# A change to a kernel

A Trainium2 kernel in raw Bass. Each change is traced through the code before it is run; then its result is given, and at the end why.

## The inputs

From the reference program:

~~~python
D_MODEL = 1024
BATCH = 1
SEQ = 512
DEPTH = 1
MIX_WIDTH = D_MODEL
CONV_WIDTH = MIX_WIDTH // 2
CONV_HEADS = 8
POOL_WIDTH = MIX_WIDTH - CONV_WIDTH
CONV_K = 3
POOL_WINDOWS = (2, 4, 8, 16)
N_POOL_GROUPS = len(POOL_WINDOWS)
POOL_GROUP = POOL_WIDTH // N_POOL_GROUPS
IN_COLS = 3 * CONV_WIDTH + POOL_WIDTH
N_EXPERTS = 16
N_EXPERT_GROUPS = 4
EXPERTS_PER_GROUP = N_EXPERTS // N_EXPERT_GROUPS
TOP_K = 2
D_EXPERT = D_MODEL // 2
EPS = 1e-6
kernel_name = "hybrid_conv_pool_grouped_moe_block"
_drawn_inputs = setup_inputs
def setup_inputs(seed: int = 0) -> dict:
    key = jax.random.key(seed)
    ks = jax.random.split(key, 20)
    f32 = jnp.float32
    d = D_MODEL
    nrm = lambda k, shape, sc: jax.random.normal(k, shape, f32) * sc
    return {
        "x": nrm(ks[0], (BATCH, SEQ, d), 1.0),
        "c": nrm(ks[1], (BATCH, d), 1.0),
        "w_in": nrm(ks[2], (DEPTH, d, IN_COLS), d ** -0.5),
        "conv_w": nrm(ks[3], (DEPTH, CONV_K, CONV_WIDTH), CONV_K ** -0.5),
        "pool_w": nrm(ks[4], (DEPTH, N_POOL_GROUPS, POOL_GROUP, POOL_GROUP), POOL_GROUP ** -0.5),
        "pool_scale": 1.0 + nrm(ks[5], (DEPTH, POOL_WIDTH), 0.1),
        "w_out": nrm(ks[6], (DEPTH, MIX_WIDTH, d), MIX_WIDTH ** -0.5),
        "norm1_g": 1.0 + nrm(ks[7], (DEPTH, d), 0.05),
        "norm2_g": 1.0 + nrm(ks[8], (DEPTH, d), 0.05),
        "w_ada": nrm(ks[9], (DEPTH, d, 6 * d), 0.5 * d ** -0.5),
        "b_ada": nrm(ks[10], (DEPTH, 6 * d), 0.02),
        "w_router": nrm(ks[11], (d, N_EXPERTS), d ** -0.5),
        "router_bias": nrm(ks[12], (N_EXPERTS,), 0.01),
        "w_gate_up": nrm(ks[13], (DEPTH, N_EXPERTS, d, 2 * D_EXPERT), d ** -0.5),
        "w_down": nrm(ks[14], (DEPTH, N_EXPERTS, D_EXPERT, d), D_EXPERT ** -0.5),
        "final_g": 1.0 + nrm(ks[15], (d,), 0.05),
    }
def setup_inputs(seed=0):
    import zlib
    import numpy as np
    out = dict(_drawn_inputs(seed))
    spreads = {}
    factors = {}
    for name, (base, spread) in spreads.items():
        noise = np.random.default_rng([zlib.crc32(name.encode()), seed]).standard_normal(out[name].shape)
        drawn = base * np.exp(spread * noise) if base else spread * noise
        out[name] = __import__('jax').numpy.asarray(drawn.astype(out[name].dtype))
    for name, factor in factors.items():
        out[name] = (out[name] * factor).astype(out[name].dtype)
    return out
~~~

## The kernel

This version passes the check below. Parts that the changes do not touch are left out, as marked.

~~~python
from contextlib import ExitStack
# ... lines 2 to 7 stand in the diff
ALU = mybir.AluOpType
ACT = mybir.ActivationFunctionType
AX_X = mybir.AxisListType.X
P = 128
EPS = 1e-6
BIG = 1e30
def hybrid_block(nc, x, c, w_in, conv_w, pool_w, pool_scale, w_out, norm1_g, norm2_g,
                 w_ada, b_ada, w_router, router_bias, w_gate_up, w_down, final_g, out):
    T, D = x.shape[1], x.shape[2]
    NT, KD = T // P, D // P
    CW = conv_w.shape[2]
    NC = CW // P
    NG = pool_w.shape[1]
    WINDOWS = [2 << g for g in range(NG)]
    PAD = WINDOWS[-1]
    TAPS = conv_w.shape[1]
    E = w_router.shape[1]
    GRP = 4
    EG = E // GRP
    F = w_down.shape[2]
    KF = F // P
    HALF = D // 2
    PIECE = 4 * D
# ... lines 31 to 33 left out
    with ctx:
        def sb(name, shape, dt=F32):
            return ctx.enter_context(nc.sbuf_tensor(name, shape, dt))
        def sem(name):
# ... lines 38 to 46 stand in the diff
        scale2_bc = sb("scale2_bc", [P, D])
        shift2_bc = sb("shift2_bc", [P, D])
        mixbuf = sb("mixbuf", [P, 4 * (PAD + T)])
        ident = sb("ident", [P, P])
        ones = sb("ones", [P, P])
        before = sb("before", [P, P], BF16)
# ... lines 53 to 56 left out
        mod1 = sb("mod1", [P, 2, KD])
# ... lines 58 to 69 left out
        vpad, sum_a, sum_b, gpad = (mixbuf[:, i * (PAD + T):(i + 1) * (PAD + T)] for i in range(4))
        route = [mixbuf[:, i * NT * E:(i + 1) * NT * E] for i in range(22)]
        tail = mixbuf[:, 22 * NT * E:]
        combine = tail[:, 0:2 * NT].rearrange("p (i t) -> p i t", i=2)
# ... lines 74 to 96 stand in the diff
        res = [ring_flat[:, (2 * NT + t) * D:(2 * NT + t + 1) * D] for t in range(NT)]
        h2_dram = nc.dram_tensor("h2_rows", [T, D], F32)
        y_dram = nc.dram_tensor("y_rows", [MAIN + MOST_OVER * P, D], F32)
        prm_in, wr_in, bias_in, poolw_in, norm2_in, final_in = (
            sem(n) for n in ("prm_in", "wr_in", "bias_in", "poolw_in", "norm2_in", "final_in"))
        ada1_in = [sem(f"ada1_in{i}") for i in range(8)]
# ... lines 103 to 109 stand in the diff
        prmT_pe, prmT_ok, cact_ok, ada_ok, acc_used = (
# ... lines 111 to 124 stand in the diff
        icnt_ok, filled = sem("icnt_ok"), sem("filled")
# ... lines 126 to 133 stand in the diff
                                       "hid", "hidT_pe", "hidT", "y_pe", "y"))
        o_gathered, o_stored, o_order, o_seen = (sem("over_" + n) for n in ("gathered", "stored", "order", "seen"))
        all_rows, fin_rstd, fin_stat, fin_sq, fin_root, res_ok, out_in = (
            sem(n) for n in ("all_rows", "fin_rstd", "fin_stat", "fin_sq", "fin_root", "res_ok", "out_in"))
        tok_in = [sem(f"tok_in{t}") for t in range(NT)]
        tiles = [("v", g) for g in range(NG)] + [(m, i) for i in range(NC) for m in ("C", "h", "B")]
        GROUP = {"B": 0, "C": 1, "h": 2, "v": 3}
        WSLOT = {"v": 4, "C": 5, "h": 0, "B": 1}
        WORDER = ["v", "C", "h", "B"]
        n_act = n_dve = 0
        freed = []
        for m, _ in tiles:
            if m in ("v", "C"):
                n_act += 1
                freed.append((act_ev, n_act))
# ... lines 149 to 160 stand in the diff
                src = w_ada[0, half * 4 * P:(half * 4 + 4) * P, j * D:(j + 1) * D].rearrange("(k p) n -> p k n", p=P)
                for q in range(0, 4, ks):
                    sp.dma_start(ring_k[to][:, q:q + ks, :], src[:, q:q + ks, :]).then_inc(signals[q // ks], 16)
            ada(0, 0, 0, ada1_in[0:2], 2)
            sp.dma_start(x_sb[:, :, :], x[0].rearrange("(t p) d -> p t d", p=P)).then_inc(x_in, 16)
# ... lines 166 to 168 left out
            for n, m in enumerate(WORDER):
                if m == "h":
                    sp.wait_ge(ada_ok, 4)
                if m == "B":
                    sp.wait_ge(ada_ok, 8)
# ... lines 174 to 193 stand in the diff
            def down(e, to):
                src = w_down[0, bass.ds(e, 1)]
# ... lines 196 to 217 stand in the diff
            with sp.Fori(LOOP, E - 1, 2) as e:
                refill(e, 0)
                refill(e + 1, 3)
            refill(E - 1, 0)
            sp.wait_ge(y_pe, E - 2)
            down(E - 1, 5)
            sp.wait_ge(over_ok, 1)
            n_over = sp.value_load(over_n[0:1, 0:1], min_val=0, max_val=MOST_OVER)
            sp.wait_ge(y_pe, E)
            with sp.If(n_over > 0):
                with sp.Fori(0, n_over) as o:
                    sp.wait_ge(o_pick, o + 1)
                    sp.sem_inc(o_seen, 1)
# ... lines 231 to 241 left out
        def _(pool):
# ... lines 243 to 264 left out
            iota(desc[:], [[-1, GRP]], GRP, 0).then_inc(const_ok, 1)
            iota(tok_id[:, :, 0], [[0, NT]], 0, 1).then_inc(const_ok, 1)
            iota(tok_id[:, :, 1], [[P, NT]], 0, 0).then_inc(const_ok, 1)
            for j in range(2, 6):
                pool.wait_ge(*((acc_used, j - 1) if j < 4 else (bc_pe, j - 3)))
                nc.gpsimd.memset(acc[:, j % 2, :], 0.0).then_inc(acc_zero, 1)
                pool.wait_ge(acc_zero, j + 1)
# ... lines 272 to 279 stand in the diff
            for e in range(2):
                pool.wait_ge(idx_ok, 1)
                gather(idx_main[:, e:e + 1], xg[e], gathered[e])
            for e in range(E):
                if e + 2 < E:
                    if (e + 2) % GRP == 0:
                        pool.wait_ge(idx_ok, (e + 2) // GRP + 1)
                    pool.wait_ge(sel_pe, e + 1)
                    gather(idx_main[:, e + 2:e + 3], xg[e % 2], gathered[e % 2])
                pool.wait_ge(y_ok, 2 * (e + 1))
                pool.dma_start(y_dram[e * P:(e + 1) * P, :], y_sb[e % 2]).then_inc(stored[e % 2], 16)
# ... lines 291 to 309 left out
        def _(act):
            rows = 2 * KD
# ... lines 312 to 315 left out
            act.dma_start(prm[rows + TAPS * NC:32, :], pool_scale.rearrange("l (i p) -> (l i) p", p=P)).then_inc(prm_in, 16)
            act.dma_start(pool_w_sb, pool_w[0].rearrange("g c d -> c g d")).then_inc(poolw_in, 16)
            act.dma_start(wr[:, :, :], w_router.rearrange("(k p) e -> p k e", p=P)).then_inc(wr_in, 16)
            act.dma_start(bias_bc[:, :], router_bias.rearrange("(a e) -> a e", a=1).to_broadcast([P, E])).then_inc(bias_in, 16)
            act.dma_start(scale2_bc[:, :], norm2_g.to_broadcast([P, D])).then_inc(norm2_in, 16)
            act.wait_ge(prmT_ok, 1)
            nc.scalar.activation(c_act[:], prmT[:, 0:KD], ACT.Silu).then_inc(cact_ok, 1)
# ... lines 323 to 328 left out
            act.wait_ge(rstd_ok, 1)
            act.wait_ge(sq_ok, NT)
# ... lines 331 to 347 stand in the diff
                        act.wait_ge(pooled_ok, i)
                    nc.scalar.activation(vpad[:, PAD:], bank[n % 4][:], ACT.Copy).then_inc(act_ev, 1)
                if m == "C":
                    if i == 0:
# ... lines 352 to 361 stand in the diff
                                         scale=prmT[:, o:o + 1]).then_inc(pool_ev, 1)
                j = REDUCE_AFTER.get(n)
                if j in (2, 3):
                    act.wait_ge(bc_pe, j - 1)
# ... lines 366 to 371 stand in the diff
                act.wait_ge(ms2_ok, t + 1)
                nc.scalar.activation(stat[:, 1, t:t + 1], stat[:, 3, t:t + 1], ACT.Sqrt).then_inc(root2_ok, 1)
                act.wait_ge(rstd2_ok, t + 1)
                act.wait_ge(sq2_ok, t + 1)
                nc.scalar.activation(h2[t], x_sb[:, t, :], ACT.Copy, scale=stat[:, 2, t:t + 1]).then_inc(xn2_ok, 1)
                if t == NT - 1:
                    act.wait_ge(gate2_pe, 1)
                    for h in range(2):
                        nc.scalar.activation(gate_bc[:, h * HALF:(h + 1) * HALF], bank[h][:], ACT.Copy).then_inc(gate2_ok, 1)
                act.wait_ge(h2T_pe, t + 1)
                if t >= 1:
                    act.wait_ge(logit_pe, t)
                for h in range(2):
# ... lines 385 to 426 stand in the diff
                nc.scalar.activation(res[t], x_sb[:, t, :], ACT.Square, accum_out=stat[:, 0, t:t + 1]).then_inc(fin_sq, 1)
                act.wait_ge(fin_stat, t + 1)
                nc.scalar.activation(stat[:, 1, t:t + 1], stat[:, 3, t:t + 1], ACT.Sqrt).then_inc(fin_root, 1)
        @block.vector
        def _(dve):
# ... lines 432 to 437 left out
            def mean_square(cols, signal):
                V.tensor_scalar(stat[:, 3, cols], stat[:, 0, cols], 1.0 / D, EPS, ALU.mult, ALU.add).then_inc(signal, 1)
# ... lines 440 to 449 left out
            def ada(j, k):
                n = 8 * j + k
                if j < 2:
                    dve.wait_ge(ada1_in[n // 2], 16)
                else:
                    dve.wait_ge(ada2_in[(n - 16) // 4], 16)
                if k == 0:
                    dve.wait_ge(brow_in[j], 16)
                if n:
                    dve.wait_ge(ada_ok, n)
                V.scalar_tensor_tensor(out=acc[:, j % 2, :], in0=ring_k[ADA_SLOTS[j][k // 4]][:, k % 4, :],
                                       scalar=c_act[:, k:k + 1], in1=acc[:, j % 2, :],
                                       op0=ALU.mult, op1=ALU.add).then_inc(ada_ok, 1)
# ... lines 463 to 477 left out
            V.tensor_copy(mod1[:, 0, :], bank[7][:, 0:KD]).then_inc(mod1_ok, 1)
# ... lines 479 to 491 stand in the diff
                    for s in range(i + 1):
# ... lines 493 to 496 left out
                    o = yT[:, NC + i, :]
                    link(V.tensor_tensor(o[:, 0:win], src[:, PAD:PAD + win], icnt[:, 0:win], ALU.mult))
                    link(V.tensor_tensor(o[:, 0:win], o[:, 0:win], vpad[:, PAD:PAD + win], ALU.subtract))
# ... lines 500 to 506 stand in the diff
                    dve.wait_ge(dve_ev, 2 * i + 1)
                    tap = lambda k: prmT[:, 2 * KD + k * NC + i:2 * KD + k * NC + i + 1]
                    link(V.tensor_scalar(sum_b[:, 0:T], gpad[:, 0:T], tap(0), None, ALU.mult))
                    for k in range(1, TAPS):
# ... lines 511 to 522 stand in the diff
                    for h in range(2):
# ... lines 524 to 535 stand in the diff
                    link(V.tensor_tensor(h2[t][:, cols], bank[2 * (t % 2) + h][:], gate_bc[:, cols], ALU.mult))
                V.tensor_tensor(x_sb[:, t, :], x_sb[:, t, :], h2[t], ALU.add).then_inc(x2_ok, 1)
                one = slice(t, t + 1)
# ... lines 539 to 542 left out
                inverse_root(one, t + 1, rstd2_ok)
# ... lines 544 to 549 stand in the diff
                return ap.rearrange("p (t g j) -> p t g j", t=NT, g=EG)
            def mid(ap):
                return ap.unsqueeze(2).to_broadcast([P, NT, EG, GRP])
            def last(ap):
# ... lines 554 to 594 left out
            low, high = rows4(11), rows4(11, n1)
# ... lines 596 to 627 left out
            def read_numbers(b):
                dve.wait_ge(idx_pe, b + 1)
                mine = slice(b * GRP, (b + 1) * GRP)
                V.tensor_copy(idx_main[:, mine], bank[7][:, mine]).then_inc(idx_ok, 1)
# ... lines 632 to 637 stand in the diff
            read_numbers(2)
# ... lines 639 to 655 left out
            for i, m in enumerate((m_low, m_high)):
                tt(route[20], m, slot, ALU.mult)
                link(V.tensor_reduce(over_rel[:, i, :], te(route[20]), AX_X, ALU.add))
            V.tensor_copy(slot_u[:], over_rel[:]).then_inc(slots_ok, 1)
            dve.wait_ge(slots_ok, 1)
# ... lines 661 to 666 stand in the diff
            def rows(e, i, free):
                if free is not None:
                    dve.wait_ge(stored[i], free)
                dve.wait_ge(y_pe, e + 1)
                for h in range(2):
# ... lines 672 to 689 stand in the diff
            n_over = dve.value_load(over_n[0:1, 0:1], min_val=0, max_val=MOST_OVER)
            for i in range(2):
                dve.wait_ge(stored[i], 16 * (E // 2))
            with dve.If(n_over > 0):
                with dve.Fori(0, n_over) as o:
# ... lines 695 to 713 left out
                    for h in range(2):
                        cols = slice(h * HALF, (h + 1) * HALF)
# ... lines 716 to 739 left out
        def _(pe):
            mm = nc.tensor.matmul
# ... lines 742 to 746 left out
            for k in range(KD):
                for t in range(NT):
                    last = nc.tensor.transpose(bank[k][:, t * P:(t + 1) * P],
# ... lines 750 to 753 left out
            for j in range(2):
                pe.wait_ge(ada_ok, 8 * (j + 1))
                for k in range(KD):
                    last = mm(bank[7][:, j * KD + k:j * KD + k + 1], acc[:, j, k * P:(k + 1) * P], ones[:, 0:1],
                              start=True, stop=True)
                last.then_inc(acc_used, 1)
            def pool_map(g):
# ... lines 761 to 765 left out
                mm(bank[4 + g % 2][:], pool_w_sb[:, g, :], yT[:, NC + g, :], start=True, stop=True).then_inc(pool_pe, 1)
            def spread(j, b, signal):
                pe.wait_ge(ada_ok, 8 * (j + 1))
# ... lines 769 to 785 stand in the diff
                    j = REDUCE_AFTER[n]
# ... lines 787 to 789 left out
            def logits(t):
                pe.wait_ge(h2_ok, t + 1)
                for k in range(KD):
                    last = nc.tensor.transpose(bank[4 + k // 4][:, (k % 4) * P:(k % 4 + 1) * P],
                                               h2[t][:, k * P:(k + 1) * P], ident[:])
                last.then_inc(h2T_pe, 1)
                pe.wait_ge(h2T_ok, 2 * t + 2)
# ... lines 797 to 803 stand in the diff
            for t in range(NT):
                if t >= 2:
                    pe.wait_ge(x2_ok, t - 1)
# ... lines 807 to 813 stand in the diff
                if t >= 1:
# ... lines 815 to 821 left out
            for t in range(NT + 1):
                for q in range(min(t + 1, NT)):
                    last = mm(bank[7][:, t * E:(t + 1) * E], before[:] if q == t else ones_h[:], mask[:, q, :],
                              start=q == 0, stop=q == min(t, NT - 1))
            last.then_inc(rank_pe, 1)
            def sel(e, i, value):
                pe.wait_ge(gathered[i], value)
                for k in range(KD):
                    last = nc.tensor.transpose(bank[5 + k // 4][:, (k % 4) * P:(k % 4 + 1) * P],
                                               xg[i][:, k * P:(k + 1) * P], ident[:])
                last.then_inc(sel_pe, 1)
            for b in range(E // GRP):
                pe.wait_ge(hot_ok, b + 1)
                pe.wait_ge(*((rank_ev, 2) if b == 0 else (idx_ok, b)))
                for e in range(b * GRP, (b + 1) * GRP):
                    for t in range(NT):
                        for i in range(2):
# ... lines 839 to 854 stand in the diff
                        last = mm(bank[2 + h][:], hidT[:, k, :], ring_k[slot][:, k, h * HALF:(h + 1) * HALF],
                                  start=k == 0, stop=k == KF - 1)
                return last
            def hidden(e):
                pe.wait_ge(hid_ok, e + 1)
                for k in range(KF):
                    last = nc.tensor.transpose(bank[4][:, k * P:(k + 1) * P], hid[:, k * P:(k + 1) * P], ident[:])
                last.then_inc(hidT_pe, 1)
            def down_rows(e, slot, value):
                pe.wait_ge(slot_in[slot], value)
                pe.wait_ge(hidT_ok, e + 1)
# ... lines 866 to 887 stand in the diff
            expert(2, False)
            with pe.Fori(LOOP, E - 1, 2) as e:
                expert(e, True)
                expert(e + 1, False)
            expert(E - 1, True)
            pe.wait_ge(y_ok, 2 * E - 2)
# ... lines 894 to 896 left out
            with pe.If(n_over > 0):
                with pe.Fori(0, n_over) as o:
                    pe.wait_ge(o_order, STEPS_OVER * o + 2 * NT + 2)
                    for t in range(NT):
                        for i in range(2):
                            last = mm(bank[7][:, 0:1], over_hot[:, t, :], tok_id[:, t, i:i + 1],
                                      start=t == 0 and i == 0, stop=t == NT - 1 and i == 1)
                    last.then_inc(o_idx_pe, 1)
                    pe.wait_ge(o_gathered, 16 * o + 16)
                    for k in range(KD):
                        last = nc.tensor.transpose(bank[5 + k // 4][:, (k % 4) * P:(k % 4 + 1) * P],
                                                   xg[0][:, k * P:(k + 1) * P], ident[:])
# ... lines 909 to 915 stand in the diff
                    last.then_inc(o_hidT_pe, 1)
# ... lines 917 to 938 left out
~~~

## The check

Each version is built for the chip and then run in the instruction-level simulator with its race detector on. The run must end, and the outputs must be finite and agree with the reference within bounds. A version can fail by a data race, a semaphore race, a deadlock, NaN or inf, wrong values, a read of memory that it has not written, or a refusal by the build. The simulator fills memory that was never written with NaN and refuses most reads of bytes that still belong to an earlier tile. The race detector takes semaphore waits and drains, with what follows from them, as order. Queue order serves between TensorE's matmuls and transposes, except in the row-tile case below; on another engine it does not order a compute instruction's write after an earlier compute instruction's read, whatever the distance. It also counts as data races, when nothing orders them, two engines on one PSUM bank and 32-partition quadrant, reads included; two matmuls from different row tiles of one tiling mode into one bank and quadrant; and two Pool instructions in which different Q7 cores both read or both write the same 16 partitions, the cores being counted from each operand's start partition. A wait on an engine's compute instruction covers its earlier compute instructions. Most reads of SBUF or PSUM bytes last written under another tensor's name are refused, padding included.

## Change 1, to the kernel above

~~~diff
--- before.py
+++ after.py
@@ -2,6 +2,7 @@
 import concourse.bass as bass
 from concourse import mybir
 F32 = mybir.dt.float32
+F32R = mybir.dt.float32r
 BF16 = mybir.dt.bfloat16
 U32 = mybir.dt.uint32
 I32 = mybir.dt.int32
@@ -38,9 +39,10 @@
             return ctx.enter_context(nc.semaphore(name))
         bank = [ctx.enter_context(nc.psum_tensor(f"bank{i}", [P, HALF], F32)) for i in range(8)]
         ring = sb("ring", [P, 6, PIECE])
-        wout = sb("wout", [P, 2 * PIECE])
         x_sb = sb("x_sb", [P, NT, D])
-        hT = sb("hT", [P, KD, T])
+        high = sb("high", [P, KD * T + D], F32R)
+        low = sb("low", [P, KD * T + D], F32R)
+        work = sb("work", [P, 3 * F])
         yT = sb("yT", [P, KD, T])
         acc = sb("acc", [P, 2, D])
         gate_bc = sb("gate_bc", [P, D])
@@ -74,23 +76,26 @@
         over_rel = tail[:, 2 * NT:4 * NT].rearrange("p (i t) -> p i t", i=2)
         over_sum, over_cmp = tail[:, E:2 * E], tail[:, 2 * E:3 * E]
         over_k, over_e = tail[:, 3 * E:3 * E + 1], tail[:, 3 * E + 1:3 * E + 2]
-        onehot = wout[:, 0:2 * T * E // 4].bitcast(BF16).rearrange("p (t e j) -> p t e j", t=NT, e=E)
-        xg = [wout[:, PIECE + i * D:PIECE + (i + 1) * D] for i in range(2)]
-        y_sb = [wout[:, PIECE + (2 + i) * D:PIECE + (3 + i) * D] for i in range(2)]
         yflat = yT[:, :, :].rearrange("p k t -> p (k t)")
-        xselT = yflat[:, 0:D].rearrange("p (k j) -> p k j", k=KD)
-        silu_g = yflat[:, D:D + F]
-        hid = yflat[:, D + F:D + 2 * F]
-        hidT = yflat[:, 2 * D:2 * D + F].rearrange("p (k j) -> p k j", k=KF)
-        over_hot = yflat[:, 3 * D:3 * D + NT * P // 2].bitcast(BF16).rearrange("p (t j) -> p t j", t=NT)
-        hflat = hT[:, :, :].rearrange("p k t -> p (k t)")
-        h2 = [hflat[:, t * D:(t + 1) * D] for t in range(NT)]
-        final_bc = h2[0]
+        onehot = yflat[:, 0:T * E // 2].bitcast(BF16).rearrange("p (t e j) -> p t e j", t=NT, e=E)
+        over_selT = yflat[:, 0:D].rearrange("p (k j) -> p k j", k=KD)
+        over_hot = yflat[:, D:D + NT * P // 2].bitcast(BF16).rearrange("p (t j) -> p t j", t=NT)
+        final_bc = yflat[:, 3 * D:4 * D]
+        xg = [scale2_bc[:, :], shift2_bc[:, :]]
+        y_sb = [acc[:, 0, :], acc[:, 1, :]]
+        silu_g, hid = work[:, 0:F], work[:, F:2 * F]
+        hidT = work[:, 2 * F:3 * F].rearrange("p (k j) -> p k j", k=KF)
+        pool_w_sb = work[:, 0:NG * P].rearrange("p (g d) -> p g d", g=NG)
+        h2 = [mixbuf[:, (t % 2) * D:(t % 2 + 1) * D] for t in range(NT)]
         h2T = acc[:, 0, :].rearrange("p (k j) -> p k j", k=KD)
-        pool_w_sb = wout[:, 0:NG * P].rearrange("p (g d) -> p g d", g=NG)
-        wout_sb = wout[:, :].rearrange("p (k n) -> p k n", k=KD)
+        hT = [part[:, 0:KD * T].rearrange("p (k t) -> p k t", k=KD) for part in (high, low)]
+        wsplit = [part[:, KD * T:].rearrange("p (b k m) -> p b k m", b=2, k=4) for part in (high, low)]
+        wchunk = [part[:, 0:KD * T].rearrange("p (b n) -> p b n", b=4) for part in (high, low)]
+        xselT = [part[:, KD * T:].rearrange("p (k j) -> p k j", k=KD) for part in (high, low)]
+        as_f32 = lambda ap: ap.bitcast(F32)
         ring_k = [ring[:, s, :].rearrange("p (k n) -> p k n", k=4) for s in range(6)]
         ring_w = [ring[:, s, :].rearrange("p (k n) -> p k n", k=KD) for s in range(6)]
+        wout_k = [ring_k[2 + k // 4][:, k % 4, :] for k in range(KD)]
         ring_flat = ring[:, :, :].rearrange("p s n -> p (s n)")
         ya = [ring_flat[:, t * D:(t + 1) * D] for t in range(NT)]
         yb = [ring_flat[:, (NT + t) * D:(NT + t + 1) * D] for t in range(NT)]
@@ -103,7 +108,7 @@
         x_in = sem("x_in")
         win_in = [sem(f"win_in{i}") for i in range(4)]
         ada2_in = [sem(f"ada2_in{i}") for i in range(8)]
-        wout_in = sem("wout_in")
+        wout_in = [sem(f"wout_in{i}") for i in range(2)]
         slot_in = [sem(f"slot_in{i}") for i in range(6)]
         brow_in = [sem(f"brow_in{i}") for i in range(6)]
         const_ok, acc_zero, pads_ok, pool_order = (sem(n) for n in ("const_ok", "acc_zero", "pads_ok", "pool_order"))
@@ -111,14 +116,18 @@
             sem(n) for n in ("prmT_pe", "prmT_ok", "cact_ok", "ada_ok", "acc_used"))
         sq_ok, ms_ok, root_ok, rstd_ok, xn_ok, xT_pe, xT_ok = (
             sem(n) for n in ("sq_ok", "ms_ok", "root_ok", "rstd_ok", "xn_ok", "xT_pe", "xT_ok"))
-        mod1_ok, hT_act, hT_dve, proj_pe, act_ev, dve_ev = (
-            sem(n) for n in ("mod1_ok", "hT_act", "hT_dve", "proj_pe", "act_ev", "dve_ev"))
+        mod1_ok, proj_half, act_ev, dve_ev = (
+            sem(n) for n in ("mod1_ok", "proj_half", "act_ev", "dve_ev"))
         pooled_ok, pool_pe, pool_ev, conv_ok, bc_pe, bc_ev, shift_ok, scale_ok = (
             sem(n) for n in ("pooled_ok", "pool_pe", "pool_ev", "conv_ok", "bc_pe", "bc_ev", "shift_ok", "scale_ok"))
         mix_pe, x2_ok, sq2_ok, ms2_ok, root2_ok, rstd2_ok, xn2_ok, h2_ok = (
             sem(n) for n in ("mix_pe", "x2_ok", "sq2_ok", "ms2_ok", "root2_ok", "rstd2_ok", "xn2_ok", "h2_ok"))
-        h2T_pe, h2T_ok, logit_pe, score_ok, h2_stored = (
-            sem(n) for n in ("h2T_pe", "h2T_ok", "logit_pe", "score_ok", "h2_stored"))
+        h2T_pe, h2T_ok, logit_pe, score_ok = (
+            sem(n) for n in ("h2T_pe", "h2T_ok", "logit_pe", "score_ok"))
+        h2_stored = [sem(f"h2_stored{t}") for t in range(NT)]
+        hT_full, hT_high, hT_low, w_high, w_low = (
+            sem(n) for n in ("hT_full", "hT_high", "hT_low", "w_high", "w_low"))
+        gu_high, gu_low, chunk_pe, sel_low = (sem(n) for n in ("gu_high", "gu_low", "chunk_pe", "sel_low"))
         mask_ok, rank_pe, rank_ev, hot_ok, idx_pe, idx_ok, slots_ok, over_ok = (
             sem(n) for n in ("mask_ok", "rank_pe", "rank_ev", "hot_ok", "idx_pe", "idx_ok", "slots_ok", "over_ok"))
         gate2_pe, gate2_ok = sem("gate2_pe"), sem("gate2_ok")
@@ -126,8 +135,8 @@
         order = sem("vector_order")
         gathered = [sem("gathered0"), sem("gathered1")]
         stored = [sem("stored0"), sem("stored1")]
-        half_pe, sel_pe, sel_ok, gu_pe, silu_ok, hid_ok, hidT_pe, hidT_ok, y_pe, y_ok = (
-            sem(n) for n in ("half_pe", "sel_pe", "sel_ok", "gu_pe", "silu_ok", "hid_ok", "hidT_pe",
+        sel_pe, sel_ok, silu_ok, hid_ok, hidT_pe, hidT_ok, y_pe, y_ok = (
+            sem(n) for n in ("sel_pe", "sel_ok", "silu_ok", "hid_ok", "hidT_pe",
                              "hidT_ok", "y_pe", "y_ok"))
         o_pick, o_idx_pe, o_idx, o_sel_pe, o_sel, o_w, o_gu, o_silu, o_hid, o_hidT_pe, o_hidT, o_y_pe, o_y = (
             sem("over_" + n) for n in ("pick", "idx_pe", "idx", "sel_pe", "sel", "w", "gu", "silu",
@@ -149,12 +158,22 @@
             else:
                 n_dve += 1
                 freed.append((dve_ev, n_dve))
-        ADA_SLOTS = [(0, 1), (2, 3), (2, 3), (4, 2), (3, 4), (2, 3)]
+        ADA_SLOTS = [(0, 1), (2, 3), (2, 3), (4, 2), (3, 4), (0, 1)]
         REDUCE_AFTER = {9: 2, 11: 3, 14: 4}
-        ADA_FROM, ADA_PER = 4, 3
+        ADA_FROM, ADA_PER = 5, 3
+        BEFORE_MIX = 24
+        def w_half(n, half):
+            m, i = tiles[n]
+            return ring_w[WSLOT[m]][:, 4 * half:4 * half + 4, i * P:(i + 1) * P]
         block = ctx.enter_context(nc.Block())
         LOOP = 3
         STEPS_OVER = 2 * NT + 4
+        def gate_up_place(e, odd):
+            if isinstance(e, int) and e == 0:
+                return (4, 5), [(slot_in[4], 16), (slot_in[5], 16)]
+            if odd:
+                return (0, 1), [(slot_in[0], 8 * e + 8), (slot_in[1], 8 * e + 8)]
+            return (3, 4), [(slot_in[3], 8 * e), (slot_in[4], 8 * e + 16)]
         @block.sync
         def _(sp):
             def ada(j, half, to, signals, ks):
@@ -174,20 +193,22 @@
                 g = GROUP[m]
                 sp.dma_start(ring_w[WSLOT[m]][:, :, :],
                              w_in[0, :, g * CW:(g + 1) * CW].rearrange("(k p) n -> p k n", p=P)).then_inc(win_in[n], 16)
-            for j in range(2, 6):
+            for j in range(2, 5):
                 for half in range(2):
                     n = 2 * (j - 2) + half
                     if n == 2:
-                        sp.wait_ge(proj_pe, NG)
+                        sp.wait_ge(w_low, 2 * NG)
                     else:
                         sp.wait_ge(ada_ok, {0: 12, 1: 16}.get(n, 4 * (n + 2)))
                     ada(j, half, ADA_SLOTS[j][half], [ada2_in[n]], 4)
+            for half in range(2):
+                sp.wait_ge(ada_ok, (32, 36)[half])
+                sp.dma_start(ring_k[2 + half][:, :, :], w_out[0, half * 4 * P:(half + 1) * 4 * P, :]
+                             .rearrange("(k p) n -> p k n", p=P)).then_inc(wout_in[half], 16)
             for lo in range(0, MOST_OVER, NT):
                 n = min(NT, MOST_OVER - lo)
                 sp.dma_start(y_dram[MAIN + lo * P:MAIN + (lo + n) * P, :].rearrange("(t p) d -> p t d", p=P),
                              x_sb[:, 0:n, :]).then_inc(filled, 16)
-            sp.wait_ge(pool_pe, NG)
-            sp.dma_start(wout_sb, w_out[0].rearrange("(k p) n -> p k n", p=P)).then_inc(wout_in, 16)
             def gate_up(e, half, to):
                 src = w_gate_up[0, bass.ds(e, 1), half * 4 * P:(half * 4 + 4) * P, :]
                 sp.dma_start(ring_k[to][:, :, :], src.rearrange("a (k p) n -> p (a k) n", p=P)).then_inc(slot_in[to], 16)
@@ -196,22 +217,25 @@
                 sp.dma_start(ring_k[to][:, :, :], src.rearrange("a (k p) n -> p (a k) n", p=P)).then_inc(slot_in[to], 16)
             sp.wait_ge(ada_ok, 40)
             gate_up(0, 0, 4)
-            sp.wait_ge(proj_pe, len(tiles))
+            sp.wait_ge(w_low, 2 * len(tiles))
             gate_up(0, 1, 5)
+            ada(5, 0, 0, [ada2_in[6]], 4)
+            ada(5, 1, 1, [ada2_in[7]], 4)
+            sp.wait_ge(ada_ok, 44)
             gate_up(1, 0, 0)
+            sp.wait_ge(ada_ok, 48)
             gate_up(1, 1, 1)
-            sp.wait_ge(ada_ok, 44)
+            sp.wait_ge(mix_pe, NT)
             down(0, 2)
-            sp.wait_ge(ada_ok, 48)
             gate_up(2, 0, 3)
-            sp.wait_ge(half_pe, 1)
+            sp.wait_ge(gu_low, 4)
             gate_up(2, 1, 4)
-            sp.wait_ge(gu_pe, 1)
+            sp.wait_ge(gu_low, 8)
             down(1, 5)
             def refill(e, s):
-                sp.wait_ge(half_pe, e - 1)
+                sp.wait_ge(gu_low, 8 * e - 12)
                 gate_up(e, 0, s)
-                sp.wait_ge(gu_pe, e - 1)
+                sp.wait_ge(gu_low, 8 * e - 8)
                 gate_up(e, 1, s + 1)
                 sp.wait_ge(y_pe, e - 2)
                 down(e - 1, s + 2)
@@ -272,8 +296,9 @@
                 pool.dma_start(acc[0:1, j % 2, :], b_ada[:, j * D:(j + 1) * D]).then_inc(brow_in[j], 16)
             for t in range(NT):
                 pool.wait_ge(h2_ok, t + 1)
-                pool.dma_start(h2_dram[t * P:(t + 1) * P, :], h2[t]).then_inc(h2_stored, 16)
-            pool.wait_ge(h2_stored, 16 * NT)
+                pool.dma_start(h2_dram[t * P:(t + 1) * P, :], h2[t]).then_inc(h2_stored[t], 16)
+            for t in range(NT):
+                pool.wait_ge(h2_stored[t], 16)
             def gather(idx, to, signal):
                 pool.indirect_dma_start(out=to, out_offset=None, in_=h2_dram[:, :],
                                         in_offset=bass.IndirectOffsetOnAxis(ap=idx, axis=0)).then_inc(signal, 16)
@@ -331,17 +356,26 @@
             for t in range(NT):
                 nc.scalar.activation(yflat[:, t * D:(t + 1) * D], x_sb[:, t, :], ACT.Copy,
                                      scale=stat[:, 2, t:t + 1]).then_inc(xn_ok, 1)
+            act.wait_ge(xT_pe, KD)
             for k in range(KD):
-                act.wait_ge(xT_pe, k + 1)
-                nc.scalar.activation(hT[:, k, :], bank[k][:], ACT.Copy).then_inc(xT_ok, 1)
-            act.wait_ge(mod1_ok, 2)
-            act.wait_ge(xT_ok, KD)
-            for k in range(1, KD, 2):
-                nc.scalar.activation(hT[:, k, :], hT[:, k, :], ACT.Identity, scale=mod1[:, 1, k:k + 1],
-                                     bias=mod1[:, 0, k:k + 1]).then_inc(hT_act, 1)
-            for n, (m, i) in enumerate(tiles):
+                nc.scalar.activation(yT[:, k, :], bank[k][:], ACT.Copy).then_inc(xT_ok, 1)
+            def split_half(n, half):
+                m, i = tiles[n]
+                if i == 0 and half == 0:
+                    act.wait_ge(win_in[WORDER.index(m)], 16)
+                b = 2 * n + half
+                if b >= 2:
+                    act.wait_ge(proj_half, b - 1)
+                nc.scalar.activation(wsplit[0][:, b % 2], w_half(n, half), ACT.Copy).then_inc(w_high, 1)
+            for k in range(KD):
+                act.wait_ge(hT_full, k + 1)
+                nc.scalar.activation(hT[0][:, k, :], yT[:, k, :], ACT.Copy).then_inc(hT_high, 1)
+                if k == 1:
+                    split_half(0, 0)
+            def evacuate(n):
+                m, i = tiles[n]
                 if m == "v":
-                    act.wait_ge(proj_pe, n + 1)
+                    act.wait_ge(proj_half, 2 * n + 2)
                     if i == 0:
                         act.wait_ge(pads_ok, 3)
                     else:
@@ -352,10 +386,12 @@
                         act.wait_ge(pooled_ok, NG)
                     else:
                         act.wait_ge(dve_ev, 2 * i - 1)
-                    act.wait_ge(proj_pe, n + 1)
+                    act.wait_ge(proj_half, 2 * n + 2)
                     nc.scalar.activation(sum_a[:, 0:T], bank[n % 4][:], ACT.Copy).then_inc(act_ev, 1)
-                if 1 <= n <= NG:
-                    g = n - 1
+            def after(n):
+                evacuate(n)
+                if 2 <= n <= NG + 1:
+                    g = n - 2
                     act.wait_ge(pool_pe, g + 1)
                     o = rows + TAPS * NC + g
                     nc.scalar.activation(yT[:, NC + g, :], bank[4 + g % 2][:], ACT.Copy,
@@ -366,6 +402,13 @@
                     for h in range(2):
                         nc.scalar.activation((gate_bc if j == 2 else shift2_bc)[:, h * HALF:(h + 1) * HALF],
                                              bank[6 + h][:], ACT.Copy).then_inc(bc_ev, 1)
+            for n, (m, i) in enumerate(tiles):
+                if n:
+                    split_half(n, 0)
+                split_half(n, 1)
+                if n:
+                    after(n - 1)
+            after(len(tiles) - 1)
             for t in range(NT):
                 act.wait_ge(x2_ok, t + 1)
                 nc.scalar.activation(h2[t], x_sb[:, t, :], ACT.Square, accum_out=stat[:, 0, t:t + 1]).then_inc(sq2_ok, 1)
@@ -385,42 +428,57 @@
                     nc.scalar.activation(h2T[:, 4 * h:4 * h + 4, :].rearrange("p k j -> p (k j)"), bank[4 + h][:],
                                          ACT.Copy).then_inc(h2T_ok, 1)
             act.wait_ge(logit_pe, NT)
+            for t in range(NT):
+                act.wait_ge(h2_stored[t], 16)
             nc.scalar.activation(route[0], bank[6][:, 0:NT * E], ACT.Sigmoid).then_inc(score_ok, 1)
+            def split(e, chunks, slots, waits=None):
+                for k in chunks:
+                    if k % 4 == 0:
+                        act.wait_ge(*waits[k // 4])
+                    if not (isinstance(e, int) and e == 0 and k < 4):
+                        act.wait_ge(chunk_pe, 8 * e + k - 3)
+                    nc.scalar.activation(wchunk[0][:, k % 4], ring_k[slots[k // 4]][:, k % 4, :],
+                                         ACT.Copy).then_inc(gu_high, 1)
             def sel_copy(e):
                 act.wait_ge(sel_pe, e + 1)
                 for h in range(2):
-                    nc.scalar.activation(xselT[:, 4 * h:4 * h + 4, :].rearrange("p k j -> p (k j)"), bank[5 + h][:],
+                    nc.scalar.activation(xselT[0][:, 4 * h:4 * h + 4, :].rearrange("p k j -> p (k j)"), bank[5 + h][:],
                                          ACT.Copy).then_inc(sel_ok, 1)
             def silu(e):
-                act.wait_ge(gu_pe, e + 1)
+                act.wait_ge(chunk_pe, 8 * e + 8)
                 nc.scalar.activation(silu_g, bank[0][:], ACT.Silu).then_inc(silu_ok, 1)
             def hid_copy(e):
                 act.wait_ge(hidT_pe, e + 1)
                 nc.scalar.activation(hidT.rearrange("p k j -> p (k j)"), bank[4][:], ACT.Copy).then_inc(hidT_ok, 1)
+            def expert(e, odd, last=False):
+                split(e, range(4, KD), *gate_up_place(e, odd))
+                silu(e)
+                if not last:
+                    sel_copy(e + 1)
+                    split(e + 1, range(4), *gate_up_place(e + 1, not odd))
+                hid_copy(e)
+            act.wait_ge(proj_half, 2 * len(tiles))
+            split(0, range(4), *gate_up_place(0, False))
             sel_copy(0)
             for e in range(LOOP):
-                silu(e)
-                sel_copy(e + 1)
-                hid_copy(e)
-            with act.Fori(LOOP, E - 1) as e:
-                silu(e)
-                sel_copy(e + 1)
-                hid_copy(e)
-            silu(E - 1)
-            hid_copy(E - 1)
+                expert(e, e % 2 == 1)
+            with act.Fori(LOOP, E - 1, 2) as e:
+                expert(e, True)
+                expert(e + 1, False)
+            expert(E - 1, True, last=True)
             act.wait_ge(over_ok, 1)
             n_over = act.value_load(over_n[0:1, 0:1], min_val=0, max_val=MOST_OVER)
             with act.If(n_over > 0):
                 with act.Fori(0, n_over) as o:
                     act.wait_ge(o_sel_pe, o + 1)
                     for h in range(2):
-                        nc.scalar.activation(xselT[:, 4 * h:4 * h + 4, :].rearrange("p k j -> p (k j)"), bank[5 + h][:],
-                                             ACT.Copy).then_inc(o_sel, 1)
+                        nc.scalar.activation(over_selT[:, 4 * h:4 * h + 4, :].rearrange("p k j -> p (k j)"),
+                                             bank[5 + h][:], ACT.Copy).then_inc(o_sel, 1)
                     act.wait_ge(o_gu, o + 1)
                     nc.scalar.activation(silu_g, bank[0][:], ACT.Silu).then_inc(o_silu, 1)
                     act.wait_ge(o_hidT_pe, o + 1)
                     nc.scalar.activation(hidT.rearrange("p k j -> p (k j)"), bank[4][:], ACT.Copy).then_inc(o_hidT, 1)
-            act.wait_ge(h2_stored, 16 * NT)
+            act.wait_ge(idx_ok, E // GRP)
             act.dma_start(final_bc, final_g.rearrange("(a d) -> a d", a=1).to_broadcast([P, D])).then_inc(final_in, 16)
             for t in range(NT):
                 act.wait_ge(all_rows, t + 1)
@@ -479,13 +537,27 @@
             V.scalar_tensor_tensor(out=mod1[:, 1, :], in0=bank[7][:, KD:2 * KD], scalar=1.0, in1=prmT[:, KD:2 * KD],
                                    op0=ALU.add, op1=ALU.mult).then_inc(mod1_ok, 1)
             dve.wait_ge(mod1_ok, 2)
-            dve.wait_ge(xT_ok, KD)
-            for k in range(0, KD, 2):
-                V.tensor_scalar(hT[:, k, :], hT[:, k, :], mod1[:, 1, k:k + 1], mod1[:, 0, k:k + 1],
-                                ALU.mult, ALU.add).then_inc(hT_dve, 1)
+            def norm_low(k):
+                dve.wait_ge(hT_high, k + 1)
+                V.tensor_tensor(hT[1][:, k, :], yT[:, k, :], as_f32(hT[0][:, k, :]), ALU.subtract).then_inc(hT_low, 1)
+            def w_low_half(n, half):
+                b = 2 * n + half
+                dve.wait_ge(w_high, b + 1)
+                V.tensor_tensor(wsplit[1][:, b % 2], w_half(n, half), as_f32(wsplit[0][:, b % 2]),
+                                ALU.subtract).then_inc(w_low, 1)
+            for k in range(KD):
+                dve.wait_ge(xT_ok, k + 1)
+                V.tensor_scalar(yT[:, k, :], yT[:, k, :], mod1[:, 1, k:k + 1], mod1[:, 0, k:k + 1],
+                                ALU.mult, ALU.add).then_inc(hT_full, 1)
+                if k:
+                    norm_low(k - 1)
+                if k == 2:
+                    w_low_half(0, 0)
+            norm_low(KD - 1)
             todo = [(j, k) for j in range(2, 6) for k in range(KD)]
             dve.wait_ge(icnt_ok, 1)
-            for n, (m, i) in enumerate(tiles):
+            def after(n):
+                m, i = tiles[n]
                 if m == "v":
                     dve.wait_ge(act_ev, i + 1)
                     src, win = vpad, WINDOWS[i]
@@ -500,7 +572,7 @@
                     V.scalar_tensor_tensor(out=o[:, win:], in0=src[:, PAD + win:], scalar=1.0 / win,
                                            in1=vpad[:, PAD + win:], op0=ALU.mult, op1=ALU.subtract).then_inc(pooled_ok, 1)
                 if m == "h":
-                    dve.wait_ge(proj_pe, n + 1)
+                    dve.wait_ge(proj_half, 2 * n + 2)
                     dve.wait_ge(act_ev, NG + i + 1)
                     V.tensor_tensor(gpad[:, TAPS - 1:TAPS - 1 + T], bank[n % 4][:], sum_a[:, 0:T],
                                     ALU.mult).then_inc(dve_ev, 1)
@@ -511,12 +583,8 @@
                         link(V.scalar_tensor_tensor(out=sum_b[:, 0:T], in0=gpad[:, k:k + T], scalar=tap(k),
                                                     in1=sum_b[:, 0:T], op0=ALU.mult, op1=ALU.add))
                 if m == "B":
-                    dve.wait_ge(proj_pe, n + 1)
+                    dve.wait_ge(proj_half, 2 * n + 2)
                     V.tensor_tensor(yT[:, i, :], bank[n % 4][:], sum_b[:, 0:T], ALU.mult).then_inc(dve_ev, 1)
-                if n >= ADA_FROM:
-                    for j, k in todo[:ADA_PER]:
-                        ada(j, k)
-                    todo = todo[ADA_PER:]
                 if REDUCE_AFTER.get(n) == 4:
                     dve.wait_ge(bc_pe, 3)
                     dve.wait_ge(norm2_in, 16)
@@ -524,12 +592,24 @@
                         part = scale2_bc[:, h * HALF:(h + 1) * HALF]
                         V.scalar_tensor_tensor(out=part, in0=bank[6 + h][:], scalar=1.0, in1=part,
                                                op0=ALU.add, op1=ALU.mult).then_inc(scale_ok, 1)
-            for j, k in todo:
-                ada(j, k)
+            for n in range(len(tiles)):
+                if n:
+                    w_low_half(n, 0)
+                w_low_half(n, 1)
+                if n:
+                    after(n - 1)
+                if n >= ADA_FROM:
+                    for j, k in todo[:min(ADA_PER, len(todo) - (48 - 16 - BEFORE_MIX))]:
+                        ada(j, k)
+                    todo = todo[min(ADA_PER, len(todo) - (48 - 16 - BEFORE_MIX)):]
+            after(len(tiles) - 1)
             dve.wait_ge(filled, 32)
             dve.wait_ge(bc_ev, 4)
             dve.wait_ge(scale_ok, 2)
             for t in range(NT):
+                if t >= 2:
+                    dve.wait_ge(h2T_pe, t - 1)
+                    dve.wait_ge(h2_stored[t - 2], 16)
                 dve.wait_ge(mix_pe, t + 1)
                 for h in range(2):
                     cols = slice(h * HALF, (h + 1) * HALF)
@@ -544,6 +624,10 @@
                 dve.wait_ge(xn2_ok, t + 1)
                 link(V.tensor_tensor(h2[t], h2[t], scale2_bc[:], ALU.mult))
                 V.tensor_tensor(h2[t], h2[t], shift2_bc[:], ALU.add).then_inc(h2_ok, 1)
+                if t < NT - 1:
+                    for j, k in todo[:3]:
+                        ada(j, k)
+                    todo = todo[3:]
             def tt(to, a, b, op):
                 link(V.tensor_tensor(to, a, b, op))
             def by(ap, **k):
@@ -632,6 +716,11 @@
             token_numbers(0)
             token_numbers(1)
             read_numbers(0)
+            dve.wait_ge(proj_half, 2 * len(tiles))
+            for k in range(4):
+                dve.wait_ge(gu_high, k + 1)
+                V.tensor_tensor(wchunk[1][:, k], ring_k[4][:, k, :], as_f32(wchunk[0][:, k]),
+                                ALU.subtract).then_inc(gu_low, 1)
             token_numbers(2)
             read_numbers(1)
             token_numbers(3)
@@ -661,6 +750,18 @@
             link(V.tensor_scalar(over_rel[:], over_rel[:], float(-MAIN), None, ALU.add))
             link(V.memset(over_k[:], 0.0))
             V.tensor_copy(over_n[:, 0:1], over_sum[:, E - 1:E]).then_inc(over_ok, 1)
+            def split_low(e, chunks, slots, waits=None):
+                for k in chunks:
+                    dve.wait_ge(gu_high, 8 * e + k + 1)
+                    V.tensor_tensor(wchunk[1][:, k % 4], ring_k[slots[k // 4]][:, k % 4, :],
+                                    as_f32(wchunk[0][:, k % 4]), ALU.subtract).then_inc(gu_low, 1)
+            def tokens_low(e):
+                for h in range(2):
+                    dve.wait_ge(sel_ok, 2 * e + h + 1)
+                    cols = slice(4 * h, 4 * h + 4)
+                    V.tensor_tensor(xselT[1][:, cols, :].rearrange("p k j -> p (k j)"), bank[5 + h][:],
+                                    as_f32(xselT[0][:, cols, :].rearrange("p k j -> p (k j)")),
+                                    ALU.subtract).then_inc(sel_low, 1)
             def hidden(e):
                 dve.wait_ge(silu_ok, e + 1)
                 V.tensor_tensor(hid, bank[1][:], silu_g, ALU.mult).then_inc(hid_ok, 1)
@@ -672,18 +773,22 @@
                     cols = slice(h * HALF, (h + 1) * HALF)
                     V.tensor_tensor(y_sb[i][:, cols], bank[2 + h][:], gate_bc[:, cols], ALU.mult).then_inc(y_ok, 1)
             dve.wait_ge(gate2_ok, 2)
-            hidden(0)
-            hidden(1)
-            rows(0, 0, None)
-            hidden(2)
-            rows(1, 1, None)
+            tokens_low(0)
+            def expert(e, odd, free, last=False):
+                split_low(e, range(4, KD), *gate_up_place(e, odd))
+                hidden(e)
+                if not last:
+                    tokens_low(e + 1)
+                    split_low(e + 1, range(4), *gate_up_place(e + 1, not odd))
+                if not (isinstance(e, int) and e == 0):
+                    rows(e - 1, 0 if odd else 1, free)
+            expert(0, False, None)
+            expert(1, True, None)
+            expert(2, False, None)
             with dve.Fori(LOOP, E - 1, 2) as e:
-                hidden(e)
-                rows(e - 1, 0, (e - 1) * 8)
-                hidden(e + 1)
-                rows(e, 1, (e - 1) * 8)
-            hidden(E - 1)
-            rows(E - 2, 0, (E - 2) * 8)
+                expert(e, True, (e - 1) * 8)
+                expert(e + 1, False, (e - 1) * 8)
+            expert(E - 1, True, (E - 2) * 8, last=True)
             rows(E - 1, 1, (E - 2) * 8)
             STEPS = STEPS_OVER
             dve.wait_ge(over_ok, 1)
@@ -769,17 +874,20 @@
                 for h in range(2):
                     last = mm(bank[b + h][:], ones[:], acc[:, j % 2, h * HALF:(h + 1) * HALF], start=True, stop=True)
                 last.then_inc(signal, 1)
-            for n, (m, i) in enumerate(tiles):
-                if i == 0:
-                    pe.wait_ge(win_in[WORDER.index(m)], 16)
+            for n in range(len(tiles)):
                 if n >= 4:
                     pe.wait_ge(*freed[n - 4])
                 for k in range(KD):
+                    if k % 4 == 0:
+                        b = 2 * n + k // 4
+                        pe.wait_ge(w_low, b + 1)
                     if n == 0:
-                        pe.wait_ge(hT_act if k % 2 else hT_dve, k // 2 + 1)
-                    last = mm(bank[n % 4][:], ring_w[WSLOT[m]][:, k, i * P:(i + 1) * P], hT[:, k, :],
-                              start=k == 0, stop=k == KD - 1)
-                last.then_inc(proj_pe, 1)
+                        pe.wait_ge(hT_low, k + 1)
+                    for q, (w, h) in enumerate(((0, 0), (0, 1), (1, 0))):
+                        last = mm(bank[n % 4][:], wsplit[w][:, b % 2, k % 4, :], hT[h][:, k, :],
+                                  start=k == 0 and q == 0, stop=k == KD - 1 and q == 2)
+                    if k % 4 == 3:
+                        last.then_inc(proj_half, 1)
                 if 1 <= n <= NG:
                     pool_map(n - 1)
                 if n in REDUCE_AFTER:
@@ -797,7 +905,8 @@
                 for k in range(KD):
                     last = mm(bank[6][:, t * E:(t + 1) * E], h2T[:, k, :], wr[:, k, :], start=k == 0, stop=k == KD - 1)
                 last.then_inc(logit_pe, 1)
-            pe.wait_ge(wout_in, 16)
+            for half in range(2):
+                pe.wait_ge(wout_in[half], 16)
             pe.wait_ge(dve_ev, 2 * NC)
             pe.wait_ge(pool_ev, NG)
             pe.wait_ge(wr_in, 16)
@@ -807,7 +916,7 @@
                 for h in range(2):
                     for k in range(KD):
                         last = mm(bank[2 * (t % 2) + h][:], yT[:, k, t * P:(t + 1) * P],
-                                  wout_sb[:, k, h * HALF:(h + 1) * HALF], start=k == 0, stop=k == KD - 1)
+                                  wout_k[k][:, h * HALF:(h + 1) * HALF], start=k == 0, stop=k == KD - 1)
                 last.then_inc(mix_pe, 1)
                 if t == 0:
                     pe.wait_ge(scale_ok, 2)
@@ -839,16 +948,14 @@
                             last = mm(bank[7][:, e:e + 1], onehot[:, t, e, :], tok_id[:, t, i:i + 1],
                                       start=t == 0 and i == 0, stop=t == NT - 1 and i == 1)
                 last.then_inc(idx_pe, 1)
-            def gate_up(waits, slots):
+            def gate_up(e):
                 for k in range(KD):
-                    if waits and k % 4 == 0:
-                        pe.wait_ge(*waits[k // 4])
-                    for h in range(2):
-                        last = mm(bank[h][:], xselT[:, k, :], ring_k[slots[k // 4]][:, k % 4, h * F:(h + 1) * F],
-                                  start=k == 0, stop=k == KD - 1)
-                    if k == 3 and waits:
-                        last.then_inc(half_pe, 1)
-                return last
+                    pe.wait_ge(gu_low, 8 * e + k + 1)
+                    for q, (a, w) in enumerate(((0, 0), (0, 1), (1, 0))):
+                        for h in range(2):
+                            last = mm(bank[h][:], xselT[a][:, k, :], wchunk[w][:, k % 4, h * F:(h + 1) * F],
+                                      start=k == 0 and q == 0, stop=k == KD - 1 and q == 2)
+                    last.then_inc(chunk_pe, 1)
             def down(slot):
                 for h in range(2):
                     for k in range(KF):
@@ -866,22 +973,18 @@
                 down(slot).then_inc(y_pe, 1)
             def expert(e, odd):
                 h16 = 8 * (e - 1) if odd else 8 * e
-                pe.wait_ge(sel_ok, 2 * e + 2)
-                if odd:
-                    waits, slots, d_slot, d_value = [(slot_in[0], h16 + 16), (slot_in[1], h16 + 16)], (0, 1), 2, h16 + 16
-                else:
-                    waits, slots, d_slot, d_value = [(slot_in[3], h16), (slot_in[4], h16 + 16)], (3, 4), 5, h16 + 16
-                gate_up(waits, slots).then_inc(gu_pe, 1)
+                pe.wait_ge(sel_low, 2 * e + 2)
+                gate_up(e)
                 if not (isinstance(e, int) and e == E - 1):
                     sel(e + 1, 0 if odd else 1, h16 + 32 if odd else h16 + 16)
                 if not (isinstance(e, int) and e == 1):
                     pe.wait_ge(y_ok, 2 * e - 2)
-                down_rows(e - 1, d_slot, d_value)
+                down_rows(e - 1, 2 if odd else 5, h16 + 16)
                 hidden(e)
             sel(0, 0, 16)
             pe.wait_ge(gate2_ok, 2)
-            pe.wait_ge(sel_ok, 2)
-            gate_up([(slot_in[4], 16), (slot_in[5], 16)], (4, 5)).then_inc(gu_pe, 1)
+            pe.wait_ge(sel_low, 2)
+            gate_up(0)
             sel(1, 1, 16)
             hidden(0)
             expert(1, True)
@@ -909,7 +1012,11 @@
                     last.then_inc(o_sel_pe, 1)
                     pe.wait_ge(o_sel, 2 * o + 2)
                     pe.wait_ge(o_w, 48 * o + 48)
-                    gate_up(None, (0, 1)).then_inc(o_gu, 1)
+                    for k in range(KD):
+                        for h in range(2):
+                            last = mm(bank[h][:], over_selT[:, k, :], ring_k[k // 4][:, k % 4, h * F:(h + 1) * F],
+                                      start=k == 0, stop=k == KD - 1)
+                    last.then_inc(o_gu, 1)
                     pe.wait_ge(o_hid, o + 1)
                     for k in range(KF):
                         last = nc.tensor.transpose(bank[4][:, k * P:(k + 1) * P], hid[:, k * P:(k + 1) * P], ident[:])
~~~

### Trace

1. The hunks in order.
 - Tensors: `wout` and `hT` go. `high` and `low` (F32R, 5120 words each) and `work` (1536 words) arrive.
 - Views: `onehot`, `final_bc`, `over_selT`, `over_hot` go into `yT`; `xg` into `scale2_bc`/`shift2_bc`; `y_sb` into `acc`; `h2` into two halves of `mixbuf`; `pool_w_sb` into `work`; w_out into ring slots 2 and 3.
 - Semaphores: `proj_half`, `hT_full/high/low`, `w_high/low`, `gu_high/low`, `chunk_pe`, `sel_low` replace `proj_pe`, `hT_act/dve`, `half_pe`, `gu_pe`; `h2_stored` and `wout_in` become lists.
 - Schedule: `ADA_SLOTS[5]`, `ADA_FROM`, `BEFORE_MIX`, `gate_up_place`.
 - SP loads, Pool stores, and the ACT, DVE and PE bodies follow, with three matmuls per product.

2. Space and operands. Removed: 32 KiB + 16 KiB. Added: 20 + 20 + 6 KiB. The sum shrinks by 2 KiB. Both matmul sides are F32R in the split products (`wsplit`×`hT`, `xselT`×`wchunk`), written as F32R by ACT and DVE; DVE reads the high part through `as_f32`. Mix, down and the overflow products stay F32 on both sides. Shapes: `wsplit` 2·4·128 = 1024, `wchunk` 4·1024 = 4096, both exact. Each DVE subtract has at most one PSUM input.

3. Does copying into `yT` overwrite rows still being transposed? ACT now waits `xT_pe, KD` first, so every transpose is finished. DVE modulates `yT[k]` after `xT_ok, k+1`; ACT copies after `hT_full, k+1`; `norm_low(k)` waits `hT_high, k+1`, which also orders DVE's own write before its read. First trips: DVE k=2 calls `w_low_half(0,0)`, needing `w_high` 1, given by ACT after k=1, which needs only `hT_full` 2. No cycle arises.

4. The weight double buffer. ACT at b waits `proj_half, b-1`, the count meaning half b-2 is consumed. DVE at b waits `w_high, b+1`, PE waits `w_low, b+1`. For b=2: ACT waits 1. For b=31: 30. Overwriting `wsplit[0]` also follows DVE's read, through w_low and then PE.

5. Can the tile loop stall? ACT trip n needs `proj_half` 2n for its second half, so tile n-1 is complete. That tile needs `freed[n-5]`, released in trip n-4. Trip 1: `evacuate(0)`, then DVE `after(0)`, then PE's `pool_map(0)` after tile 1. `pool_ev` for g comes in `after(g+2)`, when `pool_map(g)` behind tile g+1 has been reachable. C at n=4 waits `pooled_ok` 4, produced by DVE `after(3)` in trip 4, while ACT evacuates in trip 5. The lines inside `pool_map` are left out; these orders meet what the visible counts require.

6. The ada schedule. `todo` has 32 entries; trips n=5..12 take 3 each, 24 in all, then `min(3, 0)` takes none. spread(2) after tile 9 needs ada_ok 24, met in trip 7; spread(3) after tile 11 needs 32, met in trip 10; spread(4) after tile 14 needs 40, met in trip 12. ada(4,0) is entry 16, in trip 10, and waits `brow_in[4]`, which Pool gives after bc_pe 1, from PE behind tile 9. DVE has already supplied w_low 20 by then. That closes.

7. Ring slots on SP. Slot 4 (v weights) reloads at w_low 8. Slot 2 reloads at ada_ok 20, slot 3 at 24, slot 4 at 28, matching their last readers. w_out goes to slot 2 at 32 and slot 3 at 36. Gate-up half goes to slot 4 at 40. Slots 5, 0 and 1 wait for w_low 32, all tiles. Slots 0 and 1 hold ada 5 until 44 and 48. Slots 2 and 3 refill only after `mix_pe, NT`.

8. ada 5 inside the mix loop: t=0,1,2 take 3, 3, 2, so ada_ok 48 is reached in trip 2. The position of spread(5) is in lines left out. ACT reads its result from banks 0 and 1 at t=3, so it must follow mix(2). DVE trip 2 needs only mix_pe 3, `h2T_pe` 1 and `h2_stored[0]`, so no cycle is visible. It accumulates in `acc[1]`, while `h2T` is `acc[0]`.

9. Is a half of `mixbuf` reused too early? h2[2] reuses h2[0]. DVE waits `h2T_pe, t-1` = 1 (PE done) and `h2_stored[0]` (the DMA done); ACT's writes follow `x2_ok`. For t=3: 2 and `h2_stored[1]`. At t=0 the old vpad/sum reads come before mix_pe through dve_ev 8 and pool_ev 4. route[0] is written after logit_pe 4 and all four `h2_stored` waits.

10. Reused tensors. `onehot` takes 4096 words, all of `yT`; mix is over by mix_pe 4. `final_bc` lands after `idx_ok, E // GRP`, so every onehot read is done. `over_selT` and `over_hot` occupy disjoint ranges below 3D. Gathers into `scale2_bc` and `shift2_bc` follow idx_ok 1, later than DVE's last use. `y_sb` rows follow y_pe, hence the logits and spread reads. `silu_g` over `pool_w_sb` follows PE's chunks.

11. Expert counts. Expert 0 uses slots 4, 5 at 16; expert 1 slots 0, 1 at 16; expert 2 slot 3 at 16 and slot 4 at 32; expert 3 slots 0, 1 at 32. `refill(3,0)` waits gu_low 12 and 16: expert 1's halves. `refill(4,3)` waits 20 and 24. gu_low follows gu_high, so ACT's read is covered too. down(1) in slot 5 is the second load there, value 32, matching e=2's `h16 + 16`. Last rows: free 112 = 7·16.

12. Chunk ring: ACT waits chunk_pe 8e+k-3. For e=0, k=4: 1. For e=7, k=0: 53, meaning chunk 52 is consumed. For e=15, k=7: 124. The first four chunks overwrite `hT`, after `proj_half` 32 on both engines.

13. Could the engines block one another? In trip e, PE does gate_up(e), sel(e+1), down(e-1), hidden(e). ACT gives chunks 4..7, silu, sel_copy(e+1), chunks 0..3 of e+1, then hid_copy(e). DVE follows the same order and ends with rows(e-1). down(e-1) needs hidT_ok e from ACT's previous trip and y_ok 2e-2 from DVE's previous trip. The loads of e+1 need SP past y_pe e-2, already reached. Pool gathers e+2 before waiting on y_ok. No cycle.

14. PSUM: ACT and DVE both read banks 5 and 6. DVE waits `sel_ok, 2e+h+1` per bank, so it reads bank 5 while ACT may read 6; the PSUM page makes different banks safe. PE rewrites them in sel(e+1) behind `sel_low, 2e+2`. Banks 0 and 1 are rewritten after hid_ok. `xselT[0]` is overwritten after sel_pe e+2, behind gate_up(e).

15. Values: hh, hl and lh are summed in one group, start at k=0, q=0 and stop at k=7, q=2, each bank alone. Only low×low is dropped, a tiny term.

16. Local `low, high` in the DVE body do not matter, as only the prebuilt lists are used there. Uses of removed names in unseen lines cannot be checked.

17. Weighing: no fault is found. The riskiest access is the reuse of h2 halves in `mixbuf` beside Pool's store, closed by `dve.wait_ge(h2_stored[t - 2], 16)`; next is the chunk ring, closed by `chunk_pe`. A pass is expected, with some doubt over F32R rules and unseen lines.

Verdict before the run: it passes the check (chance of passing: 82 in 100).

### Result

The version passed the check.

## Why change 1 passed

A near version deadlocked:

~~~text
DeadlockException: Deadlock detected!
simulate(): machine quiescent with 28 timeline(s) still parked — deadlock:
  core 0 I-1987: parked on SemWait { wait: SyncWait { sync_type: semaphore, id: 189, ant_name: Some("w_low"), wait_mode: sem_ge_imm, wait_value: Some(1), wait_reg: None }, receive_overhead_ns: 12 }
  core 0 I-265: parked on SemWait { wait: SyncWait { sync_type: semaphore, id: 165, ant_name: Some("bc_pe"), wait_mode: sem_ge_imm, wait_value: Some(1), wait_reg: None }, receive_overhead_ns: 35 }
[cut]
~~~

From that version to this one:

~~~diff
--- before.py
+++ after.py
@@ -360,7 +360,17 @@
             for k in range(KD):
                 nc.scalar.activation(yT[:, k, :], bank[k][:], ACT.Copy).then_inc(xT_ok, 1)
+            def split_half(n, half):
+                m, i = tiles[n]
+                if i == 0 and half == 0:
+                    act.wait_ge(win_in[WORDER.index(m)], 16)
+                b = 2 * n + half
+                if b >= 2:
+                    act.wait_ge(proj_half, b - 1)
+                nc.scalar.activation(wsplit[0][:, b % 2], w_half(n, half), ACT.Copy).then_inc(w_high, 1)
             for k in range(KD):
                 act.wait_ge(hT_full, k + 1)
                 nc.scalar.activation(hT[0][:, k, :], yT[:, k, :], ACT.Copy).then_inc(hT_high, 1)
+                if k == 1:
+                    split_half(0, 0)
             def evacuate(n):
                 m, i = tiles[n]
@@ -394,11 +404,7 @@
                                              bank[6 + h][:], ACT.Copy).then_inc(bc_ev, 1)
             for n, (m, i) in enumerate(tiles):
-                if i == 0:
-                    act.wait_ge(win_in[WORDER.index(m)], 16)
-                for half in range(2):
-                    b = 2 * n + half
-                    if b >= 2:
-                        act.wait_ge(proj_half, b - 1)
-                    nc.scalar.activation(wsplit[0][:, b % 2], w_half(n, half), ACT.Copy).then_inc(w_high, 1)
+                if n:
+                    split_half(n, 0)
+                split_half(n, 1)
                 if n:
                     after(n - 1)
@@ -546,6 +552,5 @@
                 if k:
                     norm_low(k - 1)
-                if k == 1:
-                    dve.wait_ge(hT_full, KD if False else 2)
+                if k == 2:
                     w_low_half(0, 0)
             norm_low(KD - 1)
~~~

The riskiest place is the first weight split, where ACT and DVE wait on each other. Inside ACT's copy loop stands `if k == 1:` with `split_half(0, 0)`. That call follows `hT_full` 2 and waits on `win_in[0]`; `proj_half` is not awaited for b = 0. DVE raises `hT_full` to 3 and runs `norm_low(1)`, which needs `hT_high` 2, before `w_low_half(0, 0)` waits for `w_high` 1. ACT can supply both.

In the near version ACT split only after all eight copies, so `w_high` 1 came after `hT_full` 8. DVE called `w_low_half(0, 0)` at k = 1, with `hT_full` at 2. By the code, DVE then holds for `w_high` 1 and ACT for `hT_full` 3, and neither can move.

The message prints I-1987 parked on `w_low` 1, which is likely PE's first weight wait, starved by that cycle. I-265 on `bc_pe` 1 is likely Pool, further behind. The two parked entries of the cycle itself are not among the lines printed.

The deciding rule comes from the code: each engine issues its waits in program order, so an increment placed behind a wait cannot satisfy what that wait depends on.

On a chip. No chip run of this version is shown, and a pass in the simulator leaves that open.

The trace in hindsight. Step 3 decided it: it traced the `w_high`/`hT_full` exchange and found no cycle. Step 17 ranked other accesses as riskier.

Two steps overstate.
- Step 3, "needs only `hT_full` 2": `split_half(0, 0)` also waits `win_in[0]` 16.
- Step 8, "DVE trip 2 needs only mix_pe 3, `h2T_pe` 1 and `h2_stored[0]`": it also waits `xn2_ok` 3, among others, which ACT's trip 2 supplies.

Neither adds a cycle. The counts in steps 2, 4 to 7 and 9 to 12 recount correctly.

Steps 5, 8 and 16 touched left-out lines: `pool_map`, the place of spread(5), and unseen uses of removed names. The pass settles these and the F32R doubt for the build and simulator only.

To carry over. When one engine's split feeds another inside interleaved prologue loops, write down for each new wait which increments the partner must already have issued, and check that none of them sits behind a wait on the waiting engine's later trips.
